# A change to a kernel

A Trainium2 kernel in raw Bass. Each change is traced through the code before it is run; then its result is given, and at the end why.

## The inputs

From the reference program:

~~~python
D_MODEL = 1024
BATCH = 1
SEQ = 256
DEPTH = 2
EPS = 1e-6
MLA_HEADS = 8
MLA_Q_LORA = 256
MLA_KV_LORA = 128
MLA_NOPE = 128
MLA_ROPE = 64
MLA_V = 128
MLA_QK = MLA_NOPE + MLA_ROPE
MLA_IN = MLA_Q_LORA + MLA_KV_LORA + MLA_ROPE
ROPE_THETA = 10000.0
Q_BLOCK = 128
MLSTM_HEADS = 8
MLSTM_V = D_MODEL // MLSTM_HEADS
MLSTM_QK = MLSTM_V // 2
MLSTM_QK_TOT = MLSTM_HEADS * MLSTM_QK
MLSTM_V_TOT = MLSTM_HEADS * MLSTM_V
MLSTM_IN = 2 * MLSTM_QK_TOT + MLSTM_V_TOT + D_MODEL + 2 * MLSTM_HEADS
MLSTM_CHUNK = 64
CONV_W = 4
GATE_CAP = 15.0
D_FF = 7 * D_MODEL // 2
N_EXPERTS = 8
TOP_K = 2
N_EVEN = (DEPTH + 1) // 2
N_ODD = DEPTH // 2
GRID_W = 64
HEAD_DIM = 64
ATT_Q_HEADS = 8
ATT_KV_HEADS = 2
ATT_Q_W = ATT_Q_HEADS * HEAD_DIM
ATT_KV_W = ATT_KV_HEADS * HEAD_DIM
HY_WIDTH = 512
HY_ORDER = 2
HY_BANDS = 16
HY_EMB = 1 + 2 * HY_BANDS
HY_FFN = 64
HY_FAST_DECAY = 0.3
HY_SLOW_DECAY = 1.5
HY_TARGET = 1e-2
GLA_HEADS = 4
GLA_DK = 64
GLA_DV = 128
GLA_RANK = 16
GLA_NORMALIZER = 16.0
def setup_inputs(seed=0):
    out = dict(first_inputs(seed))
    for name, value in second_inputs(seed + 1).items():
        if name != "x":
            out[name + "_2"] = value
    return out
def setup_inputs(seed=0):
    import zlib
    import numpy as np
    out = dict(_drawn_inputs(seed))
    spreads = {}
    factors = {'ln_mix_2': 2.943,
     'attn_qnorm_2': 8.0,
     'attn_knorm_2': 8.0,
     'hy_b1_2': 4.5,
     'hy_b2_2': 3.09,
     'hy_b3_2': 2.774,
     'hy_freq_2': 7.449,
     'gla_b_lr_2': 2.712,
     'gla_onorm_2': 6.929,
     'ln_x_2': 8.0,
     'ln_mem_2': 8.0,
     'x_qnorm_2': 8.0,
     'x_knorm_2': 8.0,
     'ln_mlp_2': 3.54}
    for name, (base, spread) in spreads.items():
        noise = np.random.default_rng([zlib.crc32(name.encode()), seed]).standard_normal(out[name].shape)
        drawn = base * np.exp(spread * noise) if base else spread * noise
        out[name] = jnp.asarray(drawn.astype(out[name].dtype))
    for name, factor in factors.items():
        out[name] = (out[name] * factor).astype(out[name].dtype)
    return out
~~~

## The kernel

This version passes the check below. Parts that the changes do not touch are left out, as marked.

~~~python
import math
from contextlib import ExitStack, contextmanager
import numpy as np
import concourse.bass as bass
from concourse import mybir
F32 = mybir.dt.float32
BF16 = mybir.dt.bfloat16
F32R = mybir.dt.float32r
I32 = mybir.dt.int32
U32 = mybir.dt.uint32
ALU = mybir.AluOpType
ACT = mybir.ActivationFunctionType
AX = mybir.AxisListType
P = 128
T = 256
TT = T // P
D = 1024
KD = D // P
EPS = 1e-6
NSLOT = 6
# ... lines 21 to 23 left out
UNIT = 256
# ... lines 25 to 76 left out
    return c
# ... lines 78 to 91 stand in the diff
        return c.enter_context(nc.sbuf_tensor(f"{name}_{nc.next_id()}", shape, dt))
    class Steps:
        def __init__(self, engine, sem):
            self.engine, self.sem, self.n = engine, sem, 0
# ... lines 96 to 101 left out
    with ctx:
        ctx.enter_context(nc.allow_non_contiguous_dma(reason="small vectors"))
        ps = ctx.enter_context(nc.psum_tensor("ps", [P, 8, 512], F32))
        slots = sb(ctx, "slots", [P, NSLOT, 2048])
        w_hi = sb(ctx, "w_hi", [P, 2, 2048], F32R)
        w_lo = sb(ctx, "w_lo", [P, 2, 2048], F32R)
        res = sb(ctx, "res", [P, KD, T])
        hn = sb(ctx, "hn", [P, KD, T])
        K = {}
        ALWAYS = ("eye", "blocks64", "rot32", "rot16", "twice0", "twice1", "causal_add", "keep_st", "gla_keep", "inv_freq")
        for name in ALWAYS:
            K[name] = sb(ctx, name, list(CONST[name].shape))
        def constant(c, *names):
            for name in names:
                K[name] = sb(c, name, list(CONST[name].shape))
            return [(K[n][:, :], A["c_" + n]) for n in names]
        ones = sb(ctx, "ones", [P, P])
        zeros = sb(ctx, "zeros", [P, 512], BF16)
        eye = K["eye"]
# ... lines 121 to 126 stand in the diff
                    for dst, src in pairs[0::2]:
                        sp.dma_start(dst, src).then_inc(landed, 16)
                    sp.wait_ge(landed, 16 * len(pairs))
                @block.scalar
# ... lines 131 to 143 stand in the diff
            for u in units:
                if not any(u[0] is s for s in srcs):
# ... lines 146 to 153 stand in the diff
                    w = units[j][1]
                    return min(P, w.shape[0]), max(1, w.shape[0] // P), w.shape[1]
# ... lines 156 to 169 stand in the diff
                        if j >= NB:
                            e = units[j - NB][3]
                            pe.wait_ge(act_emptied if e == "act" else dve_emptied, by[e].index(j - NB) + 1)
                        if index[j] not in index[:j]:
                            pe.wait_ge(src_lo_done, index[j] + 1)
# ... lines 175 to 177 left out
                        rows, kt, cols = shape(j)
# ... lines 179 to 190 left out
                        else:
                            for m in range(TT):
                                for k in range(kt):
                                    for i, (ww, xx) in enumerate(three):
                                        mm = pe.matmul(b[:, m * cols:(m + 1) * cols], xx[0:rows, k, m * P:(m + 1) * P], ww[:, k, :],
                                                       start=(k == 0 and i == 0), stop=(k == kt - 1 and i == 2))
# ... lines 197 to 203 stand in the diff
                    else:
                        engine.wait_ge(hi_done, j + 1)
                        engine.tensor_tensor(view(w_lo, j % 2, j), view(slots, j % NSLOT, j), view(w_hi, j % 2, j).bitcast(F32), ALU.subtract).then_inc(lo_done, 1)
                def run(engine, e, emptied, first):
                    done = 0
# ... lines 209 to 217 left out
                def _(act):
                    run(act, "act", act_emptied,
                        lambda i: act.activation(pairs[i][0][:, :, :], whole[i], ACT.Copy).then_inc(src_hi_done, 1))
                @block.vector
                def _(dve):
                    def lo(i):
# ... lines 224 to 229 stand in the diff
                src = b[0:rows, 0:size]
# ... lines 231 to 241 left out
        def fm_units(src, w, dst, first="act"):
            order = ["act", "dve"] if first == "act" else ["dve", "act"]
            u = []
            for i, c in enumerate(range(0, w.shape[1], UNIT)):
                cols = min(UNIT, w.shape[1] - c)
                d = dst[:, c // P:(c + cols) // P, :] if cols >= P else dst[0:cols, c // P, :]
                u.append((src, w[:, c:c + cols], "fm", order[i % 2], copy_to(d)))
# ... lines 249 to 292 stand in the diff
                        dve.wait_ge(inverted, i + 1)
                        for g, tiles in enumerate(groups):
# ... lines 295 to 302 stand in the diff
                def _(pe):
                    for g, (srcs, dst) in enumerate(items):
                        if g >= 8:
                            pe.wait_ge(act_out if g % 2 == 0 else dve_out, (g - 8) // 2 + 1)
# ... lines 307 to 314 left out
                def _(act):
                    for g in range(0, len(items), 2):
                        act.wait_ge(turned, g + 1)
                        dst, b = outs(g)
                        act.activation(dst, b, ACT.Copy).then_inc(act_out, 1)
                @block.vector
                def _(dve):
                    for g in range(1, len(items), 2):
                        dve.wait_ge(turned, g + 1)
                        dst, b = outs(g)
# ... lines 325 to 348 stand in the diff
                def _(pe):
                    for i, (m, src, dst) in enumerate(pairs):
                        pe.matmul(bank(i)[:, 0:T], m, src, start=True, stop=True).then_inc(made, 1)
                @block.vector
                def _(dve):
# ... lines 354 to 364 stand in the diff
                pt = work[:, 5 * T:7 * T].rearrange("p (b k n) -> p b k n", b=2, k=TT)
# ... lines 366 to 435 left out
                def _(act):
# ... lines 437 to 463 left out
                            out(j - 2)
# ... lines 465 to 470 stand in the diff
            W = 256 if G else 512
            ND = W // 256
            NCH = width // W
            SL = 2 + ND
# ... lines 475 to 487 stand in the diff
                    xh, xl = sb(c, "x_hi", [P, KD, NT * P], F32R), sb(c, "x_lo", [P, KD, NT * P], F32R)
# ... lines 489 to 534 left out
                    def _(sp):
                        def body(j):
                            e = sp.value_load(jobs[0:1, bass.ds(j, 1)], min_val=0, max_val=NE - 1) if routed else None
                            def own(w):
                                return w[:, bass.ds(e, 1)].rearrange("p e k n -> p (e k) n") if routed else w
# ... lines 540 to 545 stand in the diff
                                    if G:
                                        sp.dma_start(t[:, :, 0:W], gw[:, k0:k0 + KH, bass.ds(chunk * W, W)]).then_inc(landed[slot], 16)
                                        sp.dma_start(t[:, :, W:2 * W], uw[:, k0:k0 + KH, bass.ds(chunk * W, W)]).then_inc(landed[slot], 16)
# ... lines 549 to 551 left out
                            def down_(a, q, chunk, parity):
                                for d in range(ND):
                                    slot = (q + d) % NS
# ... lines 555 to 633 left out
                    def _(act):
                        def source(n):
                            for g in range(2):
                                if routed:
                                    act.wait_ge(gathered, 2 * n + g + 1)
                                    act.activation(flat(xh[:, 4 * g:4 * g + 4, :]), bank(2 + g), ACT.Copy).then_inc(src_hi_done, 1)
# ... lines 640 to 647 stand in the diff
                                act.wait_ge(pair_free, slab(a1, q1) + 1 + R)
                                for tt in range(NT):
                                    act.activation(sg[:, tt, :], first_bank(tt, parity)[:, 0:W], ACT.Silu if G else ACT.Relu).then_inc(activated, 1)
                            def turned_out(a, parity):
                                for tt in range(NT):
# ... lines 653 to 662 stand in the diff
                                for d in range(ND):
# ... lines 664 to 745 left out
                        def _(dve):
                            for g in range(KD // 2):
                                dve.wait_ge(turned, g + 1)
                                dve.tensor_tensor(flat(res[:, 2 * g:2 * g + 2, :]), flat(res[:, 2 * g:2 * g + 2, :]), bank(g), ALU.add).then_inc(added, 1)
        def dump(name, ap):
            if dbg is None or name not in dbg:
                return
            with stage("saved") as (block, saved):
                @block.sync
                def _(sp):
                    sp.dma_start(dbg[name], ap).then_inc(saved, 16)
                    sp.wait_ge(saved, 16)
        def column(ap):
            return ap.rearrange("(k p) -> p k", p=P)
        with stage("set") as (block, set_):
            @block.gpsimd
# ... lines 762 to 785 stand in the diff
                ang, nn, rr = sb(c2, "ang", [P, 2, T]), sb(c2, "turns", [P, 2, T]), sb(c2, "reduced", [P, 2, T])
                posf = sb(c2, "posf", [P, T])
                with stage("step", "sined") as (block, step, sined):
# ... lines 789 to 796 left out
                    def _(act):
# ... lines 798 to 810 stand in the diff
                qr = sb(c1, "q_rope", [P, 4, T])
                kn = sb(c1, "k_nope", [P, 8, T])
                kr = sb(c1, "k_rope", [P, 1, T])
# ... lines 814 to 816 left out
                un = []
# ... lines 818 to 825 left out
                for h in range(8):
# ... lines 827 to 860 stand in the diff
            raw = sb(c, "qk_raw", [P, 8, 3 + T])
# ... lines 862 to 867 left out
                def _(pool):
                    pool.memset(raw[:, :, 0:3], 0.0).then_inc(padded, 1)
            un = []
# ... lines 871 to 874 left out
            for k in range(4):
                def gate_out(engine, b, k=k):
                    return nc.scalar.activation(flat(og[:, 2 * k:2 * k + 2, :]), b, ACT.Sigmoid)
# ... lines 878 to 883 stand in the diff
            B_neg, u, M, em = (sb(c, n, [8, T]) for n in ("B_neg", "u", "M", "em"))
# ... lines 885 to 979 left out
                def _(dve):
                    dve.tensor_tensor(flat(hh[:, :, :]), flat(hh[:, :, :]), flat(og[:, :, :]), ALU.mult).then_inc(gated, 1)
# ... lines 982 to 986 left out
        with ExitStack() as c:
# ... lines 988 to 992 left out
            htm_hi, htm_lo = sb(c, "h_hi", [P, TT, D], F32R), sb(c, "h_lo", [P, TT, D], F32R)
# ... lines 994 to 1000 stand in the diff
                    @block.scalar
                    def _(act):
                        act.activation(htm_hi[:, :, :], htm, ACT.Copy).then_inc(hi, 1)
                    @block.vector
                    def _(dve):
                        dve.wait_ge(hi, 1)
                        dve.tensor_tensor(flat(htm_lo[:, :, :]), flat(htm), flat(htm_hi[:, :, :]).bitcast(F32), ALU.subtract).then_inc(lo, 1)
# ... lines 1008 to 1014 left out
                    def _(pool):
                        pool.iota(number[:, :], [[1, NE]], base=0, channel_multiplier=0, allow_small_or_imprecise_dtypes=True).then_inc(numbered, 1)
                        pool.iota(row_number[:, :], [[1, CAP]], base=0, channel_multiplier=0, allow_small_or_imprecise_dtypes=True).then_inc(numbered, 1)
                        pool.iota(col_number[:, :], [[0, 1]], base=0, channel_multiplier=1, allow_small_or_imprecise_dtypes=True).then_inc(numbered, 1)
# ... lines 1019 to 1077 left out
                    def _(act):
                        act.wait_ge(differed, 2)
                        act.activation(gg[:, :, 1:2], gg[:, :, 0:1], ACT.Exp).then_inc(expd, 1)
# ... lines 1081 to 1100 left out
                def _(sp):
                    sp.dma_start(mem_dram, flat(memT[:, :, :])).then_inc(stored, 16)
                    sp.wait_ge(stored, 16)
        def layer(L):
            def of(name):
                ap = A[name][bass.ds(L, 1)]
                n = len(ap.shape)
                return ap.rearrange({2: "a k -> (a k)", 3: "a k n -> (a k) n", 4: "a b k n -> (a b) k n"}[n])
            with ExitStack() as c:
# ... lines 1110 to 1121 left out
                    def _(pool):
                        pool.memset(wlr[:, :, :], 0.0).then_inc(cleared, 1)
                load([(G["ln_mix"][:, :], column(of("ln_mix_2"))), (G["onorm"][:, :], column(of("gla_onorm_2"))),
# ... lines 1125 to 1128 left out
                      (hb[:, 0:1], of("hy_b1_2").rearrange("(p a) -> p a", a=1)), (hb[:, 1:2], of("hy_b2_2").rearrange("(p a) -> p a", a=1)),
# ... lines 1130 to 1136 stand in the diff
                    hc = sb(c1, "hy_convolved", [P, 12, T])
                    with ExitStack() as c2:
# ... lines 1139 to 1142 left out
                        with ExitStack() as c3:
                            aq, ak, av = sb(c3, "aq", [P, 4, T]), sb(c3, "ak", [P, 1, T]), sb(c3, "av", [P, TT, P])
                            with stage("padded") as (block, padded):
                                @block.gpsimd
                                def _(pool):
                                    pool.memset(hy[:, :, 0:1], 0.0).then_inc(padded, 1)
                                    pool.memset(hy[:, :, T + 1:T + 2], 0.0).then_inc(padded, 1)
# ... lines 1150 to 1165 left out
                            for n in range(12):
# ... lines 1167 to 1178 stand in the diff
                            for h in range(8):
# ... lines 1180 to 1200 left out
                un = []
                for b, (src, wn) in enumerate(((oa, "w_br_attn_2"), (oh_, "w_br_hyena_2"), (og, "w_br_gla_2"))):
                    wb = of(wn)
                    for n in range(4):
# ... lines 1205 to 1219 stand in the diff
            with ExitStack() as c:
                for n, name, k in (("ln_x", "ln_x_2", 8), ("ln_mem", "ln_mem_2", 8), ("x_qnorm", "x_qnorm_2", 2), ("x_knorm", "x_knorm_2", 2), ("ln_mlp", "ln_mlp_2", 8)):
                    G[n] = sb(c, n, [P, k])
                with ExitStack() as c1:
# ... lines 1224 to 1244 stand in the diff
                return
            with stage("saved") as (block, saved):
                @block.sync
                def _(sp):
                    sp.dma_start(dbg[name + "0"], ap[:, :, :]).then_inc(saved, 16)
                    sp.wait_ge(saved, 16)
# ... lines 1251 to 1264 left out
                    def _(pe):
                        for t in range(4):
                            pe.matmul(bank(t)[:, 0:T], wlr[:, t // 2, t % 2 * P:(t % 2 + 1) * P], lr[:, :], start=True, stop=True).then_inc(made, 1)
# ... lines 1268 to 1411 left out
                    def _(act):
                        for j, (h, tt) in enumerate(U):
                            act.wait_ge(summed, j + 1)
                            act.activation(o[:, h, tt * P:(tt + 1) * P], bank(3 + j % 3)[:, 0:P], ACT.Copy).then_inc(outed, 1)
# ... lines 1416 to 1418 left out
                    def _(dve):
                        dve.tensor_tensor(flat(og[:, :, :]), flat(og[:, :, :]), flat(o[:, :, :]), ALU.mult).then_inc(gated, 1)
# ... lines 1421 to 1434 left out
                        def _(pool):
                            pool.memset(h2[64:65, :], 1.0).then_inc(one, 1)
                        @block.tensor
                        def _(pe):
                            pe.matmul(bank(0)[0:64, 0:T], w1[:, :], K["hy_pos"][:, :], start=True, stop=True).then_inc(made, 1)
                            pe.wait_ge(sined, 1)
                            pe.matmul(bank(1)[0:64, 0:T], w2[:, :], h2[0:64, :], start=True, stop=True).then_inc(made, 1)
# ... lines 1442 to 1560 left out
                def _(sp):
                    sp.dma_start(out[0].rearrange("(t p) d -> p t d", p=P), y[:, :, :]).then_inc(stored, 16)
                    sp.wait_ge(stored, 16)
# ... lines 1564 to 1567 left out
    c1 = float(np.float32(6.28125))
    c2 = float(np.float32(two_pi - c1))
    c2 = float(np.float32(np.round(c2 * 2 ** 20) / 2 ** 20))
    c3 = two_pi - c1 - c2
# ... lines 1572 to 1581 left out
    arrays, A = {}, {}
# ... lines 1583 to 1585 left out
        A[name] = nc.dram_tensor(f"in_{name}_dram", a.shape, mybir.dt.from_np(a.dtype), kind="ExternalInput").ap()
# ... lines 1587 to 1590 left out
~~~

## The check

Each version is built for the chip and then run in the instruction-level simulator with its race detector on. The run must end, and the outputs must be finite and agree with the reference within bounds. A version can fail by a data race, a semaphore race, a deadlock, NaN or inf, wrong values, a read of memory that it has not written, or a refusal by the build. The simulator fills memory that was never written with NaN and refuses most reads of bytes that still belong to an earlier tile. The race detector takes semaphore waits and drains, with what follows from them, as order. Queue order serves between TensorE's matmuls and transposes, except in the row-tile case below; on another engine it does not order a compute instruction's write after an earlier compute instruction's read, whatever the distance. It also counts as data races, when nothing orders them, two engines on one PSUM bank and 32-partition quadrant, reads included; two matmuls from different row tiles of one tiling mode into one bank and quadrant; and two Pool instructions in which different Q7 cores both read or both write the same 16 partitions, the cores being counted from each operand's start partition. A wait on an engine's compute instruction covers its earlier compute instructions. Most reads of SBUF or PSUM bytes last written under another tensor's name are refused, padding included.

## Change 1, to the kernel above

~~~diff
--- before.py
+++ after.py
@@ -78,14 +78,18 @@
 CONST = constants()
 def program(nc, A, out, dbg=None, stop=None):
     ctx = ExitStack()
-    SEM0 = 120
+    AHEAD0 = 120
+    SEM0 = AHEAD0 + NSLOT
     engines = list(nc.engines.keys())
+    ahead_landed = [nc.alloc_semaphore(name=f"ahead_landed{k}", num=AHEAD0 + k) for k in range(NSLOT)]
+    fetched = [0]
+    pending = []
     @contextmanager
-    def stage(*names):
+    def stage(*names, clear_ahead=False):
         sems = [nc.alloc_semaphore(name=f"{n}_{nc.next_id()}", num=SEM0 + k) for k, n in enumerate(names)]
         with nc.Block() as block:
             yield (block, *sems)
-        nc.multi_engine_barrier(engines, sems_to_clear=range(SEM0, SEM0 + len(names)))
+        nc.multi_engine_barrier(engines, sems_to_clear=range(AHEAD0 if clear_ahead else SEM0, SEM0 + len(names)))
         for s in sems:
             nc.release_semaphore(s)
     def sb(c, name, shape, dt=F32):
@@ -121,6 +125,8 @@
         def bank(b):
             return ps[:, b, :]
         def load(pairs):
+            pairs = list(pairs) + pending
+            pending.clear()
             with stage("landed") as (block, landed):
                 @block.sync
                 def _(sp):
@@ -131,13 +137,38 @@
                 def _(act):
                     for dst, src in pairs[1::2]:
                         act.dma_start(dst, src).then_inc(landed, 16)
+        def load_later(pairs):
+            pending.extend(pairs)
+        def bring_pending(block, brought, then):
+            pairs = list(pending)
+            pending.clear()
+            @block.sync
+            def _(sp):
+                for dst, src in pairs:
+                    sp.dma_start(dst, src).then_inc(brought, 16)
+                then(sp)
+                if pairs:
+                    sp.wait_ge(brought, 16 * len(pairs))
+        def slab_view(slot, w):
+            rows, kt, cols = min(P, w.shape[0]), max(1, w.shape[0] // P), w.shape[1]
+            return slots[0:rows, slot, 0:kt * cols].rearrange("p (k n) -> p k n", k=kt)
+        def unit_slabs(units, count):
+            return [(slab_view(j, u[1]), [(slab_view(j, u[1]), u[1].rearrange("(k p) n -> p k n", p=min(P, u[1].shape[0])))])
+                    for j, u in enumerate(units[:count])]
+        def fetch_ahead(sp, slabs):
+            fetched[0] = len(slabs)
+            for k, (_, transfers) in enumerate(slabs):
+                for dst, src in transfers:
+                    sp.dma_start(dst, src).then_inc(ahead_landed[k], 16)
         def split_source(c, srcs, name):
             pairs = []
             for s in srcs:
                 pairs.append((sb(c, name + "_hi", list(s.shape), F32R), sb(c, name + "_lo", list(s.shape), F32R)))
             return pairs
-        def linear(units):
+        def linear(units, after=None):
             n = len(units)
+            here = fetched[0]
+            fetched[0] = 0
             NB = 8
             by = {e: [j for j, u in enumerate(units) if u[3] == e] for e in ("act", "dve")}
             srcs, index = [], []
@@ -146,8 +177,8 @@
                     srcs.append(u[0])
                 index.append(next(i for i, s in enumerate(srcs) if s is u[0]))
             with ExitStack() as c, stage(*[f"landed{s}" for s in range(NSLOT)], "products_done", "act_emptied", "dve_emptied",
-                                         "src_hi_done", "src_lo_done", "hi_done", "lo_done") as (block, *sems):
-                landed, (products_done, act_emptied, dve_emptied, src_hi_done, src_lo_done, hi_done, lo_done) = sems[:NSLOT], sems[NSLOT:]
+                                         "src_hi_done", "src_lo_done", "hi_done", "lo_done", "brought", clear_ahead=True) as (block, *sems):
+                landed, (products_done, act_emptied, dve_emptied, src_hi_done, src_lo_done, hi_done, lo_done, brought) = sems[:NSLOT], sems[NSLOT:]
                 pairs = split_source(c, srcs, "x")
                 whole = [s[:, :, :] for s in srcs]
                 def shape(j):
@@ -156,14 +187,14 @@
                 def view(tensor, k, j):
                     rows, kt, cols = shape(j)
                     return tensor[0:rows, k, 0:kt * cols].rearrange("p (k n) -> p k n", k=kt)
-                @block.sync
-                def _(sp):
-                    for j in range(n):
+                def slabs_in(sp):
+                    for j in range(here, n):
                         if j >= NSLOT:
                             sp.wait_ge(lo_done, j - NSLOT + 1)
                             if shape(j - NSLOT)[2] < P:
                                 sp.wait_ge(products_done, j - NSLOT + 1)
                         sp.dma_start(view(slots, j % NSLOT, j), units[j][1].rearrange("(k p) n -> p k n", p=shape(j)[0])).then_inc(landed[j % NSLOT], 16)
+                bring_pending(block, brought, slabs_in)
                 @block.tensor
                 def _(pe):
                     for j, (src, w, kind, _, _) in enumerate(units):
@@ -197,7 +228,10 @@
                         mm.then_inc(products_done, 1)
                 def split(engine, j, e):
                     if e == "act":
-                        engine.wait_ge(landed[j % NSLOT], 16 * (j // NSLOT + 1))
+                        if j < here:
+                            engine.wait_ge(ahead_landed[j], 16)
+                        else:
+                            engine.wait_ge(landed[j % NSLOT], 16 * (j // NSLOT + (j % NSLOT >= here)))
                         if j >= 2:
                             engine.wait_ge(products_done, j - 1)
                         engine.activation(view(w_hi, j % 2, j), view(slots, j % NSLOT, j), ACT.Copy).then_inc(hi_done, 1)
@@ -224,6 +258,8 @@
                         dve.wait_ge(src_hi_done, i + 1)
                         dve.tensor_tensor(pairs[i][1][:, :, :], whole[i], pairs[i][0][:, :, :].bitcast(F32), ALU.subtract).then_inc(src_lo_done, 1)
                     run(dve, "dve", dve_emptied, lo)
+                    if after:
+                        after(dve, len(by["dve"]), dve_emptied)
         def copy_to(dst):
             rows, size = dst.shape[0], int(np.prod(dst.shape[1:]))
             def f(engine, b):
@@ -249,44 +285,69 @@
             return u
         def residual_units(src, w):
             return [(src, w[:, c:c + UNIT], "fm", "dve", add_to(res[:, c // P:c // P + 2, :])) for c in range(0, D, UNIT)]
-        def rmsnorm(parts):
-            with ExitStack() as c, stage("squared", "summed", "shifted", "rooted", "inverted", "scaled") as \
-                    (block, squared, summed, shifted, rooted, inverted, scaled):
+        def rmsnorm(parts, ahead=()):
+            with ExitStack() as c, stage("squared", "dve_squared", "halved", "summed", "shifted", "rooted", "inverted", "scaled", "brought") as \
+                    (block, squared, dve_squared, halved, summed, shifted, rooted, inverted, scaled, brought):
+                bring_pending(block, brought, lambda sp: fetch_ahead(sp, ahead))
                 sq, ms, rs = [], [], []
                 for i, (src, groups, mat, width, gain, dst) in enumerate(parts):
-                    sq.append(slots[:, i, 0:src.shape[1] * T].rearrange("p (k n) -> p k n", n=T))
-                    ms.append(slots[:, 4 + i, 0:len(groups) * T].rearrange("p (k n) -> p k n", n=T))
+                    sq.append(slots[:, NSLOT - 1 - i, 0:src.shape[1] * T].rearrange("p (k n) -> p k n", n=T))
+                    ms.append(slots[:, NSLOT - 1 - len(parts) - i, 0:len(groups) * T].rearrange("p (k n) -> p k n", n=T))
                     rs.append(ms[i])
+                assert len(ahead) <= NSLOT - 2 * len(parts)
                 nb = 0
                 area = []
                 for part in parts:
                     g = len(part[1])
                     area.append(ps[:, nb:nb + (g + 1) // 2, :].rearrange("p b n -> p (b n)"))
                     nb += (g + 1) // 2
+                whole = [len(part[1]) == 1 and len(part[1][0]) == KD for part in parts]
+                HALF, QUARTER = KD // 2, KD // 4
+                summed_tiles = [[list(range(HALF))] if w else part[1] for w, part in zip(whole, parts)]
                 @block.scalar
                 def _(act):
                     for i, (src, groups, mat, width, gain, dst) in enumerate(parts):
-                        act.activation(sq[i], src, ACT.Square).then_inc(squared, 1)
+                        if whole[i]:
+                            for k in (0, QUARTER):
+                                act.activation(sq[i][:, k:k + QUARTER, :], src[:, k:k + QUARTER, :], ACT.Square).then_inc(squared, 1)
+                        else:
+                            act.activation(sq[i], src, ACT.Square).then_inc(squared, 2)
                     for i in range(len(parts)):
                         act.wait_ge(shifted, i + 1)
                         act.activation(ms[i], ms[i], ACT.Sqrt).then_inc(rooted, 1)
                 @block.tensor
                 def _(pe):
+                    n = 0
                     for i, (src, groups, mat, width, gain, dst) in enumerate(parts):
-                        pe.wait_ge(squared, i + 1)
-                        for g, tiles in enumerate(groups):
+                        if not whole[i]:
+                            pe.wait_ge(squared, 2 * i + 2)
+                        for g, tiles in enumerate(summed_tiles[i]):
                             for k in tiles:
+                                if whole[i] and k % QUARTER == 0:
+                                    n += 1
+                                    pe.wait_ge(halved, n)
                                 mm = pe.matmul(area[i][:, g * T:(g + 1) * T], mat[:, :], sq[i][:, k, :],
                                                start=(k == tiles[0]), stop=(k == tiles[-1]))
                         mm.then_inc(summed, 1)
                 @block.vector
                 def _(dve):
+                    n = 0
+                    for i, (src, groups, mat, width, gain, dst) in enumerate(parts):
+                        if whole[i]:
+                            for k in (0, QUARTER):
+                                own = slice(HALF + k, HALF + k + QUARTER)
+                                dve.tensor_tensor(sq[i][:, own, :], src[:, own, :], src[:, own, :], ALU.mult).then_inc(dve_squared, 1)
+                            for k in (0, QUARTER):
+                                n += 1
+                                dve.wait_ge(dve_squared, n)
+                                dve.wait_ge(squared, 2 * i + k // QUARTER + 1)
+                                dve.tensor_tensor(sq[i][:, k:k + QUARTER, :], sq[i][:, k:k + QUARTER, :],
+                                                  sq[i][:, HALF + k:HALF + k + QUARTER, :], ALU.add).then_inc(halved, 1)
                     for i, (src, groups, mat, width, gain, dst) in enumerate(parts):
                         g = len(groups)
                         dve.wait_ge(summed, i + 1)
                         dve.tensor_scalar(flat(ms[i]), area[i][:, 0:g * T], 1.0 / width, EPS,
                                           ALU.mult, ALU.add).then_inc(shifted, 1)
-                    done = 0
                     for i, (src, groups, mat, width, gain, dst) in enumerate(parts):
                         dve.wait_ge(rooted, i + 1)
                         dve.reciprocal(rs[i], ms[i]).then_inc(inverted, 1)
@@ -295,8 +356,8 @@
                             for k in tiles:
                                 dve.scalar_tensor_tensor(out=dst[:, k, :], in0=src[:, k, :], scalar=gain(k), in1=rs[i][:, g, :],
                                                          op0=ALU.mult, op1=ALU.mult).then_inc(scaled, 1)
-        def norm_model(src, gain, dst):
-            rmsnorm([(src[:, :, :], [list(range(KD))], ones, D, lambda k: gain[:, k:k + 1], dst)])
+        def norm_model(src, gain, dst, ahead=()):
+            rmsnorm([(src[:, :, :], [list(range(KD))], ones, D, lambda k: gain[:, k:k + 1], dst)], ahead)
         def transposes(items):
             with stage("turned", "act_out", "dve_out") as (block, turned, act_out, dve_out):
                 @block.tensor
@@ -325,24 +386,26 @@
                         dve.tensor_copy(dst, b).then_inc(dve_out, 1)
         def flat(x):
             return x.rearrange("p a n -> p (a n)")
-        def rotate(src, n, rot, cos, sin):
+        def rotate(items, rot, cos, sin):
+            tiles = [src[:, k, :] for src, n in items for k in range(n)]
+            n = len(tiles)
             with ExitStack() as c, stage("swapped", "sine_part", "cos_part", "turned") as (block, swapped, sine_part, cos_part, turned):
                 t1 = slots[:, 5, 0:n * T].rearrange("p (k n) -> p k n", n=T)
                 @block.tensor
                 def _(pe):
                     for k in range(n):
-                        pe.matmul(bank(k)[:, 0:T], rot[:, :], src[:, k, :], start=True, stop=True).then_inc(swapped, 1)
+                        pe.matmul(bank(k)[:, 0:T], rot[:, :], tiles[k], start=True, stop=True).then_inc(swapped, 1)
                 @block.vector
                 def _(dve):
                     for k in range(n):
                         dve.wait_ge(swapped, k + 1)
                         dve.tensor_tensor(t1[:, k, :], bank(k)[:, 0:T], sin, ALU.mult).then_inc(sine_part, 1)
                     for k in range(n):
-                        dve.tensor_tensor(src[:, k, :], src[:, k, :], cos, ALU.mult).then_inc(cos_part, 1)
+                        dve.tensor_tensor(tiles[k], tiles[k], cos, ALU.mult).then_inc(cos_part, 1)
                     for k in range(n):
                         dve.wait_ge(sine_part, k + 1)
                         dve.wait_ge(cos_part, k + 1)
-                        dve.tensor_tensor(src[:, k, :], src[:, k, :], t1[:, k, :], ALU.add).then_inc(turned, 1)
+                        dve.tensor_tensor(tiles[k], tiles[k], t1[:, k, :], ALU.add).then_inc(turned, 1)
         def spread(pairs):
             with stage("made", "out") as (block, made, outed):
                 @block.tensor
@@ -354,11 +417,14 @@
                     for i, (m, src, dst) in enumerate(pairs):
                         dve.wait_ge(made, i + 1)
                         dve.tensor_copy(dst, bank(i)[:, 0:T]).then_inc(outed, 1)
-        def attention(heads, scale, causal):
+        def attention(heads, scale, causal, ahead=()):
             U = [(h, q) for h in range(len(heads)) for q in range(TT)]
             with ExitStack() as c, stage("scored", "masked", "topped", "biased", "expd", "inverted", "weighted", "turned",
                                          "keys_first", "mixed", "out") as \
                     (block, scored, masked, topped, biased, expd, inverted, weighted, turned, keys_first, mixed, outed):
+                @block.sync
+                def _(sp):
+                    fetch_ahead(sp, ahead)
                 work = slots[:, 5, :]
                 s = work[:, 0:2 * T].rearrange("p (b n) -> p b n", b=2)
                 pr = work[:, 2 * T:5 * T].rearrange("p (b n) -> p b n", b=3)
@@ -465,6 +531,18 @@
                     turn(len(U) - 1)
                     out(len(U) - 2)
                     out(len(U) - 1)
+        def mlp_slabs(gate, up, width):
+            W, KH = (256 if gate is not None else 512), KD // 2
+            slabs = []
+            for h in range(2):
+                t = slots[:, h, :].rearrange("p (k n) -> p k n", k=KH)
+                k0 = h * KH
+                if gate is not None:
+                    transfers = [(t[:, :, 0:W], gate[:, k0:k0 + KH, 0:W]), (t[:, :, W:2 * W], up[:, k0:k0 + KH, 0:W])]
+                else:
+                    transfers = [(t[:, kk:kk + 2, :], up[:, k0 + kk:k0 + kk + 2, 0:W]) for kk in (0, 2)]
+                slabs.append((t, transfers))
+            return slabs
         def mlp(src, gate, up, down, width, routed=None):
             G = gate is not None
             NT = 1 if routed else TT
@@ -475,13 +553,16 @@
             NS = 6 if G else 4
             R = 3 if routed else 2
             KH = KD // 2
+            here = fetched[0]
+            fetched[0] = 0
             PAIRS = NCH // 2
             SLABS = NCH * SL
             with ExitStack() as outer_scope:
                 y = sb(outer_scope, "y", [P, NT, D])
                 with ExitStack() as c, stage(*[f"landed{s}" for s in range(NS)], "pair_free", "hi_done", "lo_done",
                                              "src_hi_done", "src_lo_done", "activated", "hidden", "turned", "turned_hi", "turned_lo",
-                                             "act_out", "dve_out", "chosen", "shared", "gathered", "scattered", "added") as (block, *sems):
+                                             "act_out", "dve_out", "chosen", "shared", "gathered", "scattered", "added",
+                                             clear_ahead=True) as (block, *sems):
                     landed = sems[:NS]
                     (pair_free, hi_done, lo_done, src_hi_done, src_lo_done, activated, hidden, turned, turned_hi, turned_lo,
                      act_out, dve_out, chosen, shared, gathered, scattered, added) = sems[NS:]
@@ -540,6 +621,8 @@
                             gw, uw, dw = own(gate) if G else None, own(up), own(down)
                             def first(a, q, chunk, parity, prev):
                                 for h in range(2):
+                                    if prev is None and q + h < here:
+                                        continue
                                     slot, k0 = (q + h) % NS, h * KH
                                     t = slots[:, slot, :].rearrange("p (k n) -> p k n", k=KH)
                                     sp.wait_ge(lo_done, slab(a, q + h) + 1)
@@ -640,8 +723,11 @@
                                 else:
                                     act.activation(xh[:, 4 * g:4 * g + 4, :], src[:, 4 * g:4 * g + 4, :], ACT.Copy).then_inc(src_hi_done, 1)
                         def body(j):
-                            def hi(a, q):
-                                act.wait_ge(landed[q % NS], 32 * (a * (2 * SL // NS) + q // NS + 1))
+                            def hi(a, q, prev=True):
+                                if prev is None and q < here:
+                                    act.wait_ge(ahead_landed[q], 32)
+                                else:
+                                    act.wait_ge(landed[q % NS], 32 * (a * (2 * SL // NS) + q // NS + (q % NS >= here)))
                                 act.wait_ge(pair_free, slab(a, q) + 1)
                                 act.activation(his[q % R], slots[:, q % NS, :], ACT.Copy).then_inc(hi_done, 1)
                             def activate(a, parity, a1, q1):
@@ -653,10 +739,10 @@
                                     act.wait_ge(turned, NT * (2 * a + parity) + tt + 1)
                                     act.activation(hth[:, tt, :], turn_bank(tt)[:, 0:W], ACT.Copy).then_inc(turned_hi, 1)
                             def first(a, q, chunk, parity, prev):
-                                hi(a, q)
+                                hi(a, q, prev)
                                 if prev:
                                     activate(*prev)
-                                hi(a, q + 1)
+                                hi(a, q + 1, prev)
                                 if prev:
                                     turned_out(*prev[:2])
                             def down_(a, q, chunk, parity):
@@ -762,24 +848,24 @@
             def _(pool):
                 pool.memset(ones[:, :], 1.0).then_inc(set_, 1)
                 pool.memset(zeros[:, :], 0.0).then_inc(set_, 1)
-        load([(K[n][:, :], A["c_" + n]) for n in ALWAYS])
+        load_later([(K[n][:, :], A["c_" + n]) for n in ALWAYS])
         G = {}
         def vec(c, name, ap, n):
             G[name] = sb(c, name, [P, n])
             return (G[name][:, :], column(ap))
+        load_later([vec(ctx, "norm_mix0", A["norm_mix"][0], KD), vec(ctx, "norm_mix1", A["norm_mix"][1], KD),
+              vec(ctx, "norm_ffn0", A["norm_ffn"][0], KD), vec(ctx, "norm_ffn1", A["norm_ffn"][1], KD),
+              vec(ctx, "final_norm", A["final_norm"], KD)])
         with ExitStack() as c:
             x_tm = sb(c, "x_tm", [P, TT, D])
             load([(x_tm[:, :, :], A["x"][0].rearrange("(t p) d -> p t d", p=P))])
             transposes([([(x_tm[:, t, k * P:(k + 1) * P], kk * T + t * P) for kk, k in enumerate((2 * g, 2 * g + 1)) for t in range(TT)],
                          flat(res[:, 2 * g:2 * g + 2, :])) for g in range(KD // 2)])
-        load([vec(ctx, "norm_mix0", A["norm_mix"][0], KD), vec(ctx, "norm_mix1", A["norm_mix"][1], KD),
-              vec(ctx, "norm_ffn0", A["norm_ffn"][0], KD), vec(ctx, "norm_ffn1", A["norm_ffn"][1], KD),
-              vec(ctx, "final_norm", A["final_norm"], KD)])
         dump("x", res[:, :, :])
         with ExitStack() as c:
             cos = sb(c, "cos", [P, T])
             sin = sb(c, "sin", [P, T])
-            load([vec(c, "q_norm", A["mla_q_norm"][0], 2), vec(c, "kv_norm", A["mla_kv_norm"][0], 1)])
+            load_later([vec(c, "q_norm", A["mla_q_norm"][0], 2), vec(c, "kv_norm", A["mla_kv_norm"][0], 1)])
             with ExitStack() as c2:
                 pos = sb(c2, "pos", [P, T], I32)
                 load([(pos[:, :], A["positions"][0].partition_broadcast(P))])
@@ -798,13 +884,14 @@
                         act.wait_ge(step, 3 + REDUCE_STEPS)
                         act.activation(cos[:, :], rr[:, 0, :], ACT.Sin).then_inc(sined, 1)
                         act.activation(sin[:, :], rr[:, 1, :], ACT.Sin).then_inc(sined, 1)
-            norm_model(res, G["norm_mix0"], hn)
             with ExitStack() as c1:
                 lat = sb(c1, "latents", [P, 4, T])
                 w = A["mla_w_in"][0]
-                linear([(hn, w[:, 0:256], "fm", "act", copy_to(lat[:, 0:2, :])),
-                        (hn, w[:, 256:384], "fm", "dve", copy_to(lat[:, 2, :])),
-                        (hn, w[:, 384:448], "fm", "act", copy_to(lat[0:64, 3, :]))])
+                un = [(hn, w[:, 0:256], "fm", "act", copy_to(lat[:, 0:2, :])),
+                      (hn, w[:, 256:384], "fm", "dve", copy_to(lat[:, 2, :])),
+                      (hn, w[:, 384:448], "fm", "act", copy_to(lat[0:64, 3, :]))]
+                norm_model(res, G["norm_mix0"], hn, unit_slabs(un, 3))
+                linear(un)
                 rmsnorm([(lat[:, 0:2, :], [[0, 1]], ones, 256, lambda k: G["q_norm"][:, k:k + 1], lat[:, 0:2, :]),
                          (lat[:, 2:3, :], [[0]], ones, 128, lambda k: G["kv_norm"][:, 0:1], lat[:, 2:3, :])])
                 qn = sb(c1, "q_nope", [P, 8, T])
@@ -827,34 +914,33 @@
                     un.append((lat_kv, wkv[:, h * 256 + 128:h * 256 + 256], "tm", ("act", "dve")[h % 2],
                                copy_to(vv[:, :, h * P:(h + 1) * P])))
                 linear(un)
-                rotate(qr, 4, K["rot32"], cos[:, :], sin[:, :])
-                rotate(kr, 1, K["rot32"], cos[:, :], sin[:, :])
+                rotate([(qr, 4), (kr, 1)], K["rot32"], cos[:, :], sin[:, :])
                 o = sb(c1, "o", [P, 8, T])
                 hd = []
                 for h in range(8):
                     lo = h % 2 * 64
                     hd.append(([(qn[:, h, :], kn[:, h, :]), (qr[lo:lo + 64, h // 2, :], kr[lo:lo + 64, 0, :])],
                                (lambda kt, m, h=h: vv[:, kt, h * P:(h + 1) * P]), 0, o[:, h:h + 1, :]))
-                attention(hd, 192 ** -0.5, True)
-                linear(residual_units(o, A["mla_w_out"][0]))
+                un = residual_units(o, A["mla_w_out"][0])
+                attention(hd, 192 ** -0.5, True, unit_slabs(un, 4))
+                linear(un)
         dump("mla", res[:, :, :])
         def rows(w):
             return w.rearrange("(k p) n -> p k n", p=P)
-        norm_model(res, G["norm_ffn0"], hn)
         wg, wu, wd = A["ffn_w_gate"][0], A["ffn_w_up"][0], A["ffn_w_down"][0]
+        norm_model(res, G["norm_ffn0"], hn, mlp_slabs(rows(wg), rows(wu), 3584))
         mlp(hn, rows(wg), rows(wu), rows(wd), 3584)
         dump("ffn", res[:, :, :])
         if stop == "ffn":
             return
-        norm_model(res, G["norm_mix1"], hn)
         with ExitStack() as c:
             NH = 8
             w = A["mlstm_w_in"][0]
-            load(constant(c, "row_select"))
-            load([vec(c, "head_norm", A["mlstm_head_norm"][0], 8), vec(c, "conv_b", A["mlstm_conv_b"][0], 8)])
+            load_later(constant(c, "row_select"))
+            load_later([vec(c, "head_norm", A["mlstm_head_norm"][0], 8), vec(c, "conv_b", A["mlstm_conv_b"][0], 8)])
             conv_w = sb(c, "conv_w", [P, 4, 8])
             gate_b = sb(c, "gate_b", [8, 2])
-            load([(conv_w[:, j, :], column(A["mlstm_conv_w"][0][j])) for j in range(4)]
+            load_later([(conv_w[:, j, :], column(A["mlstm_conv_w"][0][j])) for j in range(4)]
                  + [(gate_b[:, :], A["mlstm_gate_b"][0].rearrange("(a p) -> p a", p=8))])
             og = sb(c, "out_gate", [P, 8, T])
             v = sb(c, "v", [P, TT, D])
@@ -878,6 +964,7 @@
                 un.append((hn, w[:, 2048 + k * 256:2048 + (k + 1) * 256], "fm", "act", gate_out))
             un.append((hn, w[:, 3072:3080], "fm", "dve", copy_to(gi[:, :])))
             un.append((hn, w[:, 3080:3088], "fm", "dve", copy_to(gf[:, :])))
+            norm_model(res, G["norm_mix1"], hn, unit_slabs(un, 4))
             linear(un)
             one8 = sb(c, "one8", [8, T])
             bb = sb(c, "bias15", [8, 2])
@@ -994,7 +1081,7 @@
             with ExitStack() as c1:
                 htm = slots[:, 0, :].rearrange("p (t d) -> p t d", t=TT)
                 lg = sb(c1, "logits", [P, TT, NE])
-                load(constant(c1, "row_select", "earlier"))
+                load_later(constant(c1, "row_select", "earlier"))
                 linear([(hn, A["moe_router"][0], "tm", "act", copy_to(lg[:, :, :]))])
                 transposes([([(hn[:, 4 * g + k, t * P:(t + 1) * P], k * P) for k in range(4)], htm[:, t, g * 512:(g + 1) * 512]) for t in range(TT) for g in range(2)])
                 with stage("hi", "lo") as (block, hi, lo):
@@ -1130,7 +1217,6 @@
                       *[(hf[:, j:j + 1], of("hy_freq_2")[j].rearrange("(p a) -> p a", a=1)) for j in range(2)],
                       *[(wlr[16 * d:16 * d + 16, d, :], of("gla_w_lr_2")[d]) for d in range(2)],
                       *[(blr[:, d, :], column(of("gla_b_lr_2")[d])) for d in range(2)]])
-                norm_model(res, G["ln_mix"], hn)
                 gates = sb(c, "gates", [P, 24, T])
                 oa, oh_, og = (sb(c, n, [P, 4, T]) for n in ("o_attn", "o_hyena", "o_gla"))
                 with ExitStack() as c1:
@@ -1167,12 +1253,12 @@
                                 def sigmoid_out(engine, b, n=n):
                                     return nc.scalar.activation(flat(gates[:, 2 * n:2 * n + 2, :]), b, ACT.Sigmoid)
                                 un.append((hn, w_in[:, 3872 + n * 256:4128 + n * 256], "fm", "act", sigmoid_out))
+                            load_later(constant(c3, "axial_cos", "axial_sin"))
+                            norm_model(res, G["ln_mix"], hn, unit_slabs(un, 4))
                             linear(un)
-                            load(constant(c3, "axial_cos", "axial_sin"))
                             rmsnorm([(aq[:, :, :], [[k] for k in range(4)], K["blocks64"], 64, lambda k: qg[:, 0:1], aq),
                                      (ak[:, :, :], [[0]], K["blocks64"], 64, lambda k: kg[:, 0:1], ak)])
-                            rotate(aq, 4, K["rot16"], K["axial_cos"][:, :], K["axial_sin"][:, :])
-                            rotate(ak, 1, K["rot16"], K["axial_cos"][:, :], K["axial_sin"][:, :])
+                            rotate([(aq, 4), (ak, 1)], K["rot16"], K["axial_cos"][:, :], K["axial_sin"][:, :])
                             kk = sb(c3, "k_twice", [P, 2, T])
                             spread([(K["twice0"][:, :], ak[:, 0, :], kk[:, 0, :]), (K["twice1"][:, :], ak[:, 0, :], kk[:, 1, :])])
                             hd = []
@@ -1205,15 +1291,13 @@
                         def gated(engine, bk, k=8 * b + 2 * n):
                             return nc.vector.tensor_tensor(flat(gates[:, k:k + 2, :]), flat(gates[:, k:k + 2, :]), bk, ALU.mult)
                         un.append((src, wb[:, n * 256:(n + 1) * 256], "fm", "dve", gated))
-                linear(un)
-                with stage("two", "three") as (block, two, three):
-                    @block.vector
-                    def _(dve):
+                def add_branches(dve, taken, emptied):
+                    for b in (1, 2):
                         for n in range(4):
-                            dve.tensor_tensor(gates[:, 2 * n:2 * n + 2, :], gates[:, 2 * n:2 * n + 2, :], gates[:, 8 + 2 * n:10 + 2 * n, :], ALU.add).then_inc(two, 1)
-                        for n in range(4):
-                            dve.wait_ge(two, n + 1)
-                            dve.tensor_tensor(gates[:, 2 * n:2 * n + 2, :], gates[:, 2 * n:2 * n + 2, :], gates[:, 16 + 2 * n:18 + 2 * n, :], ALU.add).then_inc(three, 1)
+                            dve.wait_ge(emptied, taken + (0 if b == 1 else n + 1))
+                            dve.tensor_tensor(gates[:, 2 * n:2 * n + 2, :], gates[:, 2 * n:2 * n + 2, :],
+                                              gates[:, 8 * b + 2 * n:8 * b + 2 * n + 2, :], ALU.add).then_inc(emptied, 1)
+                linear(un, add_branches)
                 dumpl("mixed", gates[:, 0:8, :])
                 linear(residual_units(gates[:, 0:8, :], of("w_out_2")))
             dumpl("mix", res)
@@ -1224,21 +1308,23 @@
                     memT = sb(c1, "memory", [P, KD, T])
                     load([(flat(memT[:, :, :]), mem_dram)] + [(G[n][:, :], column(of(n + "_2"))) for n in ("ln_x", "ln_mem", "x_qnorm", "x_knorm", "ln_mlp")])
                     mn = sb(c1, "memory_normed", [P, KD, T])
-                    rmsnorm([(res[:, :, :], [list(range(KD))], ones, D, lambda k: G["ln_x"][:, k:k + 1], hn),
-                             (memT[:, :, :], [list(range(KD))], ones, D, lambda k: G["ln_mem"][:, k:k + 1], mn)])
                     q, k_, v = sb(c1, "q", [P, 8, T]), sb(c1, "k", [P, 8, T]), sb(c1, "v", [P, TT, D])
                     wv = of("x_wv_2")
-                    linear(fm_units(hn, of("x_wq_2"), q) + fm_units(mn, of("x_wk_2"), k_)
-                           + [(mn, wv[:, n * 256:(n + 1) * 256], "tm", ("act", "dve")[n % 2], copy_to(v[:, :, n * 256:(n + 1) * 256])) for n in range(4)])
+                    un = (fm_units(hn, of("x_wq_2"), q) + fm_units(mn, of("x_wk_2"), k_)
+                          + [(mn, wv[:, n * 256:(n + 1) * 256], "tm", ("act", "dve")[n % 2], copy_to(v[:, :, n * 256:(n + 1) * 256])) for n in range(4)])
+                    rmsnorm([(res[:, :, :], [list(range(KD))], ones, D, lambda k: G["ln_x"][:, k:k + 1], hn),
+                             (memT[:, :, :], [list(range(KD))], ones, D, lambda k: G["ln_mem"][:, k:k + 1], mn)], unit_slabs(un, 2))
+                    linear(un)
                     pairs = [[0, 1], [2, 3], [4, 5], [6, 7]]
                     rmsnorm([(q[:, :, :], pairs, ones, 256, lambda k: G["x_qnorm"][:, k % 2:k % 2 + 1], q),
                              (k_[:, :, :], pairs, ones, 256, lambda k: G["x_knorm"][:, k % 2:k % 2 + 1], k_)])
                     hd = [([(q[:, 2 * h + j, :], k_[:, 2 * h + j, :]) for j in range(2)],
                            (lambda kt, m, h=h: v[:, kt, (2 * h + m) * P:(2 * h + m + 1) * P]), 0, hn[:, 2 * h:2 * h + 2, :]) for h in range(4)]
-                    attention(hd, 256 ** -0.5, False)
-                    linear(residual_units(hn, of("x_wo_2")))
+                    un = residual_units(hn, of("x_wo_2"))
+                    attention(hd, 256 ** -0.5, False, unit_slabs(un, 4))
+                    linear(un)
                 dumpl("cross", res)
-                norm_model(res, G["ln_mlp"], hn)
+                norm_model(res, G["ln_mlp"], hn, mlp_slabs(None, rows(of("mlp_w1_2")), 4096))
             mlp(hn, None, rows(of("mlp_w1_2")), rows(of("mlp_w2_2")), 4096)
         def dumpl(name, ap):
             if dbg is None or name + "0" not in dbg:
~~~

### Trace

1. Hunks in order.
- Semaphores: `ahead_landed` takes 120–125 and `SEM0` becomes 126. `stage` gains `clear_ahead`.
- `load` also takes `pending`. New helpers: `load_later`, `bring_pending`, `slab_view`, `unit_slabs`, `fetch_ahead`.
- `linear`: `here` slabs are already fetched; `brought` and `after` are added, and the landed counts change.
- `rmsnorm`: `sq` and `ms` move to the top slots. Squaring is split between ScalarE and VectorE, and `halved` is added.
- `rotate` takes several items (up to 5 banks, slot 5). `attention` gains a sync block for `fetch_ahead`.
- `mlp_slabs`; `mlp` skips slabs already fetched, and its wait counts change.
- Call sites: loads deferred, norms moved next to their consumers, branch additions moved into `linear`.

2. Deferred loads. ALWAYS has 10 pairs and the norm gains 5; all sit in `pending` until `load([(x_tm...)])`, which issues 16 pairs and waits for `16 * len(pairs)` = 256. Only then does `transposes` read `eye`. `q_norm` and `kv_norm` go out with the `pos` load. `row_select`, `conv_w` and `gate_b` go out in the norm just before the mLSTM `linear`, whose stage waits on `brought`. The router's constants leave with the router `linear`, and the axial tables with the `ln_mix` norm, before `rotate`. Each destination's ExitStack is still open at its flush, and every printed read follows its write.

3. `linear` counts. With here=3, n=3, SP issues nothing and ScalarE waits `ahead_landed[0..2]` ≥ 16, one transfer each. With here=4: j=4 and 5 wait 16*(0+1). j=6 uses slot 0 and waits 16*(1+0)=16; slot 0's first `landed` increment is j=6 itself, so that is right. j=10 uses slot 4 and waits 32, its second load. Reloading slot 0 with j=6 waits `lo_done` ≥ 1, which follows hi of slab 0, which follows the ahead wait. All counts match.

4. Are the ahead semaphores cleared too early? `rmsnorm` and `attention` stages clear only from 126 up, so an in-flight fetch survives the barrier. The consuming `linear` or `mlp` clears 120 upward at its end, after ScalarE has waited for every fetched slab. Each fetch's next consumer is its own: `norm_model(...)` then `linear(un)` or `mlp`, `attention(...)` then `linear(un)`. A later `rmsnorm` with an empty `ahead` sets `fetched[0]` to 0 only after consumption. Nothing clears a live count.

5. Slot overlap during a fetch. One part: `sq` in slot 5, `ms` in slot 4, fetches in 0–3. Two parts: `sq` in 5 and 4, `ms` in 3 and 2, and the cross norm fetches 2 slabs into 0 and 1. The assert gives 4 and 2. `attention` uses `slots[:, 5, :]` as `work` and fetches into 0–3. Its middle lines are left out, but every printed scratch view lies in slot 5. Earlier readers of 0–3 are behind the stage barrier.

6. `rmsnorm`, whole part, i=0. ScalarE squares tiles 0–1 (squared=1), then 2–3 (squared=2). VectorE squares 4–5 and 6–7 (dve_squared 1, 2). The first add waits dve_squared ≥ 1 and squared ≥ 1, then sums 4–5 into 0–1; the second waits 2 and 2. TensorE waits halved 1 at k=0 and 2 at k=2, and accumulates tiles 0–3, so all eight squares enter the sum. For i=1, squared waits are 3 and 4, and n runs to 3 and 4. The later `dst` writes follow `summed`, which follows every square.

7. A non-whole part does `.then_inc(squared, 2)` and TensorE waits 2*i+2. The counts agree. Does an increment of 2 build? The Trainium skill's constraint list says compute semaphores increment by 1. That summary contrasts with the DMA's 16, and no printed builder check refuses another value; the doubt remains, small but real. The removed `done = 0` has no printed reader in the loop after it.

8. `rotate`. Five tiles take banks 0–4 and t1 takes 5*256=1280 of slot 5's 2048 elements. All `swapped` waits come before the first in-place cosine product, so TensorE's reads of `tiles[k]` are finished. The final add waits both parts per tile. The kr and ak tiles use the same matrix and tables as before.

9. `mlp`. Gated: SL=3, NS=6, so one load per slot per pair. SP skips slabs 0 and 1 where `prev is None`; hi waits `ahead_landed` ≥ 32, two transfers. At q=6 of pair a=0, slot 0 waits 32*(0+1+0)=32, the first in-stage load; at pair a=1, slot 2 waits 64, its second. Ungated: SL=4, NS=4, two loads per pair. q=4 waits 32*(0+1+0)=32, and q=8 waits 64: loads q=4 and then q=8. Does `prev` mean the same to SP and ScalarE? Both take it in `first`; the driver is left out. Routed: `here` is 0, since the router `linear` reset it, so the comparison adds 1 and the old formula returns. The slab contents match `gw[..., chunk 0]` in the shown gated lines.

10. Branch sums. All twelve units are "dve", so `taken` is 12. b=1 waits 12, meaning every gated product has completed, and four adds raise the count to 16. b=2, n=0 waits 13, n=3 waits 16: exactly the matching first add, on one engine. TensorE's waits use at most 4 on this semaphore (units 8–11) and are met only by the same engine's earlier increments. The old separate stage's waits are therefore replaced one for one.

11. Moved norms. `norm_mix1` now runs after the `raw` padding, which touches neither `res` nor `hn`; `ln_mix` runs after the hyena padding and still before its `linear`. `q`, `k_`, `v` allocated earlier in the cross block coexisted with the same `linear` already, so the space peak does not grow there. Semaphores: mlp needs 6+17=23, so 126–148, under 256.

12. Weighing. No certain fault appears. The residual risks are the increment of 2 and the hidden mlp driver and attention lines. The riskiest new access is the unfinished fetch crossing the stage barrier into slots 0–3, closed by `engine.wait_ge(ahead_landed[j], 16)` and its 32 counterpart in `mlp`. The forecast is that the version passes.

Verdict before the run: it passes the check (chance of passing: 87 in 100).

### Result

The version passed the check.

## Why change 1 passed

A near version failed with a semaphore race:

~~~text
SemaphoreRace: Pool (I-5205) drains, which waits for semaphore $119 brought to reach 160, the software DGE's count for the DMAs it queued on it, but the semaphore is at 32 after being decremented or cleared without a dma_reset: on hardware Pool is still waiting (dma_reset the semaphore before clearing it).
~~~

From that version to this one (the hunks that bear on the fault; 3 others are left out):

~~~diff
--- before.py
+++ after.py
@@ -83,13 +83,12 @@
     engines = list(nc.engines.keys())
     ahead_landed = [nc.alloc_semaphore(name=f"ahead_landed{k}", num=AHEAD0 + k) for k in range(NSLOT)]
-    brought = nc.alloc_semaphore(name="brought", num=AHEAD0 - 1)
     fetched = [0]
     pending = []
     @contextmanager
-    def stage(*names, first_cleared=None):
+    def stage(*names, clear_ahead=False):
         sems = [nc.alloc_semaphore(name=f"{n}_{nc.next_id()}", num=SEM0 + k) for k, n in enumerate(names)]
         with nc.Block() as block:
             yield (block, *sems)
-        nc.multi_engine_barrier(engines, sems_to_clear=range(first_cleared or SEM0, SEM0 + len(names)))
+        nc.multi_engine_barrier(engines, sems_to_clear=range(AHEAD0 if clear_ahead else SEM0, SEM0 + len(names)))
         for s in sems:
             nc.release_semaphore(s)
@@ -141,13 +140,14 @@
         def load_later(pairs):
             pending.extend(pairs)
-        def bring_pending(block):
+        def bring_pending(block, brought, then):
             pairs = list(pending)
             pending.clear()
-            if pairs:
-                @block.gpsimd
-                def _(pool):
-                    for dst, src in pairs:
-                        pool.dma_start(dst, src).then_inc(brought, 16)
-                    pool.wait_ge(brought, 16 * len(pairs))
+            @block.sync
+            def _(sp):
+                for dst, src in pairs:
+                    sp.dma_start(dst, src).then_inc(brought, 16)
+                then(sp)
+                if pairs:
+                    sp.wait_ge(brought, 16 * len(pairs))
         def slab_view(slot, w):
             rows, kt, cols = min(P, w.shape[0]), max(1, w.shape[0] // P), w.shape[1]
@@ -181,7 +178,6 @@
                 index.append(next(i for i, s in enumerate(srcs) if s is u[0]))
             with ExitStack() as c, stage(*[f"landed{s}" for s in range(NSLOT)], "products_done", "act_emptied", "dve_emptied",
-                                         "src_hi_done", "src_lo_done", "hi_done", "lo_done", first_cleared=brought.num) as (block, *sems):
-                landed, (products_done, act_emptied, dve_emptied, src_hi_done, src_lo_done, hi_done, lo_done) = sems[:NSLOT], sems[NSLOT:]
-                bring_pending(block)
+                                         "src_hi_done", "src_lo_done", "hi_done", "lo_done", "brought", clear_ahead=True) as (block, *sems):
+                landed, (products_done, act_emptied, dve_emptied, src_hi_done, src_lo_done, hi_done, lo_done, brought) = sems[:NSLOT], sems[NSLOT:]
                 pairs = split_source(c, srcs, "x")
                 whole = [s[:, :, :] for s in srcs]
@@ -200,4 +195,5 @@
                                 sp.wait_ge(products_done, j - NSLOT + 1)
                         sp.dma_start(view(slots, j % NSLOT, j), units[j][1].rearrange("(k p) n -> p k n", p=shape(j)[0])).then_inc(landed[j % NSLOT], 16)
+                bring_pending(block, brought, slabs_in)
                 @block.tensor
                 def _(pe):
@@ -291,8 +287,7 @@
             return [(src, w[:, c:c + UNIT], "fm", "dve", add_to(res[:, c // P:c // P + 2, :])) for c in range(0, D, UNIT)]
         def rmsnorm(parts, ahead=()):
-            with ExitStack() as c, stage("squared", "dve_squared", "halved", "summed", "shifted", "rooted", "inverted", "scaled") as \
-                    (block, squared, dve_squared, halved, summed, shifted, rooted, inverted, scaled):
-                bring_pending(block)
-                fetch_ahead(block, ahead)
+            with ExitStack() as c, stage("squared", "dve_squared", "halved", "summed", "shifted", "rooted", "inverted", "scaled", "brought") as \
+                    (block, squared, dve_squared, halved, summed, shifted, rooted, inverted, scaled, brought):
+                bring_pending(block, brought, lambda sp: fetch_ahead(sp, ahead))
                 sq, ms, rs = [], [], []
                 for i, (src, groups, mat, width, gain, dst) in enumerate(parts):
@@ -566,5 +563,5 @@
                                              "src_hi_done", "src_lo_done", "activated", "hidden", "turned", "turned_hi", "turned_lo",
                                              "act_out", "dve_out", "chosen", "shared", "gathered", "scattered", "added",
-                                             first_cleared=brought.num) as (block, *sems):
+                                             clear_ahead=True) as (block, *sems):
                     landed = sems[:NS]
                     (pair_free, hi_done, lo_done, src_hi_done, src_lo_done, activated, hidden, turned, turned_hi, turned_lo,
~~~

The easiest place to break was `bring_pending`, whose deferred loads share a semaphore that a barrier later clears. In the passing version `@block.sync` issues `sp.dma_start(dst, src).then_inc(brought, 16)`, and `brought` belongs to the stage. SP waits `16 * len(pairs)` before the barrier clears it, so each stage counts from zero.

The near version issued these loads from `@block.gpsimd` on one permanent `brought`, number 119, cleared by `first_cleared=brought.num`. By the call sites printed in change 1, these trips fit the message: the mLSTM norm brings 8 pairs (one constant, two vectors, four `conv_w` columns, `gate_b`), 128. `linear` clears 119. The router's `linear` brings 2 more, 32. The software DGE's own count is 128 + 32 = 160, and the Pool drain waits for that while the semaphore holds 32: exactly the message's numbers.

The deciding rule, that a semaphore used by software-DGE DMAs needs a dma_reset before it is cleared, comes from the message. What the Trainium skill adds here is which queues are software or hardware DGE (DMA: Bandwidth & Descriptors). The passing version still clears `brought` without a reset; its protection is that SP, not Pool, queues the DMAs. The prefetch counts hold separately: `ahead_landed` is cleared only under `clear_ahead=True`, after ScalarE's waits.

The trace in hindsight. Steps 3 and 4 carry the prefetch: the landed counts with `here` slabs prefetched, and `ahead_landed` being cleared only by the stage that consumes it. The trace traced when pending pairs are flushed (step 2), but no step asked which engine queues the DMAs on `brought`, or what clearing that semaphore means for a software DGE. That is the point on which the near version failed. The result settles step 7's doubt for the build and simulator: `then_inc(squared, 2)` is accepted; no chip run is shown. Step 9's agreement of `prev` between SP and ScalarE and step 5's attention scratch rested on left-out lines.

To carry over. When deferred DMAs share a semaphore that a barrier clears, check which engine queues them: for Pool's software DGE a clear without dma_reset leaves its running count above the semaphore, as the message states.
